# A change to a kernel

A Trainium2 kernel in Tile. Each change is traced through the code before it is run; then its result is given, and at the end why.

## The inputs

From the reference program:

~~~python
D_MODEL = 1024
BATCH = 1
SEQ = 512
DEPTH = 2
GRID_W = 64
CTX_LEN = 256
ALPHA = (2 * DEPTH) ** 0.25
BETA = (8 * DEPTH) ** -0.25
LN_EPS = 1e-6
D_FF = ((math.ceil(8 * D_MODEL / 3) + 255) // 256) * 256
RWKV_HEAD = 64
D_A = 3 * D_MODEL // 4
H_A = D_A // RWKV_HEAD
DECAY_LORA = 64
ICL_LORA = 64
GATE_LORA = 128
GN_EPS = 64e-5
D_B = D_MODEL - D_A
POOL_WINDOWS = (2, 4, 8, 16)
POOL_GROUP = D_B // len(POOL_WINDOWS)
C_RW = 3 * D_A + 2 * DECAY_LORA + 2 * ICL_LORA + GATE_LORA
D_IN_EVEN = C_RW + D_B
NA_HEAD = 64
H_C = D_MODEL // NA_HEAD
NA_KH = 8
NA_KW = 16
N_EVEN = (DEPTH + 1) // 2
N_ODD = DEPTH // 2
kernel_name = 'rwkv7_pool_natten_hybrid_dit'
_drawn_inputs = setup_inputs
def setup_inputs(seed: int = 0) -> dict:
    key = jax.random.key(seed)
    ks = jax.random.split(key, 32)
    D = D_MODEL
    f32 = jnp.float32
    def n(k, shape, s):
        return jax.random.normal(k, shape, f32) * s
    return {
        'x': n(ks[0], (BATCH, SEQ, D), 1.0),
        'c': n(ks[1], (BATCH, D), 1.0),
        'ctx': n(ks[2], (BATCH, CTX_LEN, D), 1.0),
        'c_ctx': n(ks[3], (D,), 1.0),
        'ada_w': n(ks[4], (DEPTH, D, 6 * D), 0.5 * D ** -0.5),
        'ada_b': n(ks[5], (DEPTH, 6 * D), 0.02),
        'ln_g': 1.0 + n(ks[6], (DEPTH, 2, D), 0.05),
        'ln_b': n(ks[7], (DEPTH, 2, D), 0.02),
        'ffn_w1': n(ks[8], (DEPTH, D, D_FF), D ** -0.5),
        'ffn_w3': n(ks[9], (DEPTH, D, D_FF), D ** -0.5),
        'ffn_w2': n(ks[10], (DEPTH, D_FF, D), BETA * D_FF ** -0.5),
        'ev_w_in': n(ks[11], (N_EVEN, D, D_IN_EVEN), D ** -0.5),
        'ev_shift_mu': jax.random.uniform(ks[12], (N_EVEN, 2, C_RW), f32, 0.0, 0.5),
        'ev_w0': jax.random.uniform(ks[13], (N_EVEN, 2, D_A), f32, -6.5, -1.5),
        'ev_w2': n(ks[14], (N_EVEN, 2, DECAY_LORA, D_A), 0.5 * DECAY_LORA ** -0.5),
        'ev_a0': n(ks[15], (N_EVEN, 2, D_A), 0.1),
        'ev_a2': n(ks[16], (N_EVEN, 2, ICL_LORA, D_A), 0.5 * ICL_LORA ** -0.5),
        'ev_g2': n(ks[17], (N_EVEN, GATE_LORA, D_A), GATE_LORA ** -0.5),
        'ev_k_k': 0.85 + n(ks[18], (N_EVEN, D_A), 0.05),
        'ev_k_a': 1.0 + n(ks[19], (N_EVEN, D_A), 0.05),
        'ev_r_k': n(ks[20], (N_EVEN, H_A, RWKV_HEAD), 0.1),
        'ev_lnx_g': 1.0 + n(ks[21], (N_EVEN, D_A), 0.05),
        'ev_lnx_b': n(ks[22], (N_EVEN, D_A), 0.02),
        'ev_pool_w': n(ks[23], (N_EVEN, len(POOL_WINDOWS), POOL_GROUP, POOL_GROUP), POOL_GROUP ** -0.5),
        'ev_pool_scale': 1.0 + n(ks[24], (N_EVEN, D_B), 0.1),
        'ev_w_out': n(ks[25], (N_EVEN, D, D), BETA * D ** -0.5),
        'od_w_in': n(ks[26], (N_ODD, D, 3 * D), D ** -0.5),
        'od_rpb': n(ks[27], (N_ODD, H_C, 2 * NA_KH - 1, 2 * NA_KW - 1), 0.05),
        'od_w_out': n(ks[28], (N_ODD, D, D), BETA * D ** -0.5),
    }
def setup_inputs(seed=0):
    import zlib
    import numpy as np
    out = dict(_drawn_inputs(seed))
    spreads = {}
    factors = {'ctx': 3.487,
     'ada_b': 5.532,
     'ev_w2': 8.0,
     'ev_a0': 8.0,
     'ev_a2': 7.004,
     'ev_k_k': 22.896,
     'ev_k_a': 8.0,
     'ev_r_k': 3.707,
     'ev_lnx_g': 28.449,
     'ev_lnx_b': 64.0,
     'ev_pool_scale': 8.0,
     'od_rpb': 64.0}
    for name, (base, spread) in spreads.items():
        noise = np.random.default_rng([zlib.crc32(name.encode()), seed]).standard_normal(out[name].shape)
        drawn = base * np.exp(spread * noise) if base else spread * noise
        out[name] = __import__('jax').numpy.asarray(drawn.astype(out[name].dtype))
    for name, factor in factors.items():
        out[name] = (out[name] * factor).astype(out[name].dtype)
    return out
~~~

## The kernel

This version passes the check below. Parts that the changes do not touch are left out, as marked.

~~~python
from contextlib import ExitStack, contextmanager, nullcontext
from itertools import islice
from types import SimpleNamespace
import numpy as np
import concourse.bass as bass
import concourse.tile as tile
from concourse import mybir
F32 = mybir.dt.float32
F32R = mybir.dt.float32r
AF = mybir.ActivationFunctionType
ALU = mybir.AluOpType
AX = mybir.AxisListType
PSUM = bass.MemoryType.PSUM
P = 128
NX_, NT_, NS_, NAR_, NA1_, NR_, NY_ = 2, 5, 4, 1, 4, 3, 4
ND_, NK_, NBK_, NGO_, NAW_ = 6, 3, 2, 3, 3
ADA0 = 12
POOL_LO = 1
SETS = 9 * "0123"
STAGES = (
    "cl", "c0", "c1 C0", "c2 C1", "cp", "c3 C2 p9", "c4 C3 p9", "m4", "c5 C4 p9", "free", "m4", "C5 p9 ll", "s14 p18 a20 l0", "s14 p27 a32 l1 L0 l2", "s14 q27 a20 L1 l3 L2", "l4 L3 l5 L4 lp", "gend", "L5", "end",
)
CBG, CAHEAD, CEV, LBG, LAHEAD, LEV_ = 1, 8, 1, 0, 0, 9
CWR_, CWL_ = 3, 3
LATL, KEYL = 9, 0
REST = 1
POOL_S = 0
LEV = dict(c=1, C=2, p=0, s=0, q=1, m=4, a=5, l=5, L=5, X=2)
MIX = (0, 1, 2, 3, 6, 7, 4, 5)
D = 1024
KD = 8
TL, TC = 512, 256
T = TL + TC
NC = T // 64
FF = 22
NP = 6
ALPHA = 4.0 ** 0.25
LN_EPS = 1e-6
GN_EPS = 64e-5
DEC = float(np.exp(-0.5)) * 0.5
V_MU0, V_MU1, V_W0, V_A0, V_KK, V_KA, V_RK, V_LG, V_LB, V_PS, V_AB, V_C = 0, 21, 42, 54, 66, 72, 78, 84, 90, 96, 98, 194
V_NG, V_NB = 210, 242
V_N = 274
C_ID, C_BO, C_BO2, C_SEL, C_KS, C_A12, C_AI, C_MU, C_N = 0, 128, 256, 258, 260, 516, 644, 708, 712
def pieces():
    return ((0, TC, 1), (TC, TL, 0))
def strided(t, dims, offset=0):
    return bass.AP(t.tensor, t.offset + offset, [t.ap[0], *dims])
def chained(*gens):
    for g in gens:
        yield from g
class Kernel:
    def __init__(self, ctx, tc, a, out):
        self.ctx, self.tc, self.nc, self.a, self.out = ctx, tc, tc.nc, a, out
        self.now = 0
        self.ps = {}
        self.const = ctx.enter_context(tc.tile_pool(name="const", bufs=1))
        self.wp = ctx.enter_context(tc.tile_pool(name="wp", bufs=2))
    @contextmanager
    def level(self, level):
        tc, old = self.tc, self.now
        tc.cur_priority += (level - old) * 1000000
        self.now = level
        yield
        tc.cur_priority -= (level - old) * 1000000
        self.now = old
    def bank(self, tag, shape=None):
        t = self.ps[tag].tile([P, 512], F32, name=tag, tag=tag, bufs=self.banks[tag])
        if shape is None:
            return t
        n = int(np.prod(shape))
        names = "abcd"[: len(shape)]
        return t[:, :n].rearrange(
            "p (%s) -> p %s" % (" ".join(names), " ".join(names)), **dict(zip(names, shape))
        )
    def split(self, raw, shape, tag="w", bufs=2, pool=None):
        pool = pool or self.split_pool
        hi = pool.tile(shape, F32R, name=tag + "hi", tag=tag + "hi", bufs=bufs)
        lo = pool.tile(shape, F32R, name=tag + "lo", tag=tag + "lo", bufs=bufs)
        self.nc.scalar.copy(out=hi, in_=raw)
        (self.nc.gpsimd if POOL_LO else self.nc.vector).tensor_tensor(out=lo, in0=raw, in1=hi, op=ALU.subtract)
        return hi, lo
    def weight(self, src, shape):
        raw = self.wp.tile(shape, F32, name="wraw", tag="wraw", bufs=3)
        self.nc.sync.dma_start(out=raw, in_=src)
        return self.split(raw, shape, bufs=2)
    def mm3(self, ps, l, r, first, last, after=None):
        (lh, ll), (rh, rl) = l, r
        mm = self.nc.tensor.matmul
        with self.tc.issue_after(after.ins) if after else nullcontext():
            mm(ps, lhsT=lh, rhs=rh, start=first, stop=False)
        mm(ps, lhsT=lh, rhs=rl, start=False, stop=False)
        self.last = mm(ps, lhsT=ll, rhs=rh, start=False, stop=last)
    def setup(self):
        nc, a = self.nc, self.a
        vec = self.const.tile([P, V_N], F32, name="vec")
        nc.sync.dma_start(out=vec, in_=a.vec)
        cst = self.const.tile([P, C_N], F32, name="cst")
# ... lines 99 to 101 left out
        nh = self.const.tile([P, 16], F32, name="nh")
        nc.vector.memset(nh, -0.5)
        self.nhalf = nh
        self.zero = self.const.tile([P, 256], mybir.dt.bfloat16, name="zero")
        nc.vector.memset(self.zero, 0.0)
        cs = self.const.tile([P, KD, 32], F32, name="cs")
        nc.vector.memset(cs, 0.0)
        cv = vec[:, V_C:V_C + 16].rearrange("p (k i) -> p k i", i=2)
        th = self.const.tile([P, KD, 2], F32, name="th")
        nc.scalar.activation(out=th, in_=cv, func=AF.Tanh, scale=0.5)
        nc.vector.tensor_scalar(out=th, in0=th, scalar1=0.5, scalar2=0.5, op0=ALU.mult, op1=ALU.add)
        nc.vector.tensor_tensor(out=cs[:, :, 0:2], in0=cv, in1=th, op=ALU.mult)
        self.cs = cs
        self.modT = self.const.tile([P, 2, 48, 2], F32, name="modT")
        for i in range(2):
            ab = vec[:, V_AB + 48 * i:V_AB + 48 * i + 48].rearrange("p (w n) -> p w n", n=8)[:, 1::3]
            nc.vector.tensor_scalar(out=ab, in0=ab, scalar1=1.0, scalar2=None, op0=ALU.add)
        om = self.const.tile([P, 21], F32, name="om")
        nc.vector.tensor_tensor(out=om, in0=vec[:, V_MU0:V_MU0 + 21], in1=vec[:, V_MU1:V_MU1 + 21], op=ALU.add)
        nc.vector.tensor_scalar(out=om, in0=om, scalar1=-1.0, scalar2=1.0, op0=ALU.mult, op1=ALU.add)
        self.om = om
        hw = self.const.tile([P, 24], F32, name="hw")
        nc.vector.tensor_scalar(out=hw, in0=vec[:, V_W0:V_W0 + 24], scalar1=0.5, scalar2=None, op0=ALU.mult)
        self.hw0, self.ha0 = hw[:, 0:12], hw[:, 12:24]
        hk = self.const.tile([P, 12], F32, name="hk")
        nc.vector.tensor_scalar(out=hk[:, 0:6], in0=vec[:, V_KA:V_KA + 6], scalar1=0.5, scalar2=None, op0=ALU.mult)
        nc.vector.tensor_scalar(out=hk[:, 6:12], in0=hk[:, 0:6], scalar1=-1.0, scalar2=1.0, op0=ALU.mult, op1=ALU.add)
        self.hka, self.oka = hk[:, 0:6], hk[:, 6:12]
        self.norm_constants()
    def ada_loads(self, groups, new):
        for layer, g in groups:
            for k in range(KD):
                w = new()
                self.nc.sync.dma_start(out=w, in_=self.a.ada_w[layer, g, :, k, :])
                yield w
    def adas(self, groups, bank, new, ahead, out):
        nc = self.nc
        loads = self.ada_loads(groups, new)
        ready = [next(loads) for _ in range(ahead)]
        for layer, g in groups:
            ps = bank()
            for k in range(KD):
                q = k % 4
                w = next(loads, None)
                if w is not None:
                    ready.append(w)
                nc.tensor.matmul(
                    ps[32 * q:32 * q + 32, :], lhsT=self.cs[:, k, :], rhs=ready.pop(0), start=k < 4, stop=k >= 4,
                    tile_position=(0, 32 * q),
                )
                yield 1
            md = out()
            nc.scalar.copy(out=md, in_=ps)
            pt = bank()[:, 0:8].rearrange("p (n i) -> p n i", i=2)
            for n in range(4):
                nc.tensor.matmul(
                    pt[:, n], lhsT=md[:, 128 * n:128 * n + 128], rhs=self.cst[:, C_SEL:C_SEL + 2], start=True, stop=True
                )
            bias = self.vec[:, V_AB + 48 * layer + 4 * g:V_AB + 48 * layer + 4 * g + 4]
            nc.vector.tensor_tensor(
                out=self.modT[:, layer, 4 * g:4 * g + 4, :], in0=pt, in1=bias.unsqueeze(2).broadcast_to([P, 4, 2]), op=ALU.add
            )
            yield 1
    def mod(self, layer, which, k, stream):
        return self.modT[:, layer, which * 8 + k, stream:stream + 1]
    def modulate(self, h, st, pools):
        nc, a = self.nc, self.a
        off, n, _ = pieces()[1 - st]
        nk, parts = KD // len(pools), []
        h[1 - st] = lambda k: tuple(x[:, k % nk, :] for x in parts[k // nk])
        for k in range(KD):
            if k % nk == 0:
                parts.append([pools[k // nk]().tile([P, nk, n], F32R, name=s) for s in ("hhi", "hlo")])
            xt = self.go("xt", n)
            nc.scalar.dma_start(out=xt, in_=a.xT[:, k, off:off + n])
            nc.vector.tensor_scalar(
                out=xt, in0=xt, scalar1=self.mod(0, 1, k, st), scalar2=self.mod(0, 0, k, st), op0=ALU.mult, op1=ALU.add
            )
            hi, lo = h[1 - st](k)
            nc.scalar.copy(out=hi, in_=xt)
            nc.vector.tensor_tensor(out=lo, in0=xt, in1=hi, op=ALU.subtract)
            yield 1
    def project(self, h, src, piece, done):
        off, n, st = piece
        with self.level(self.now - 1):
            w = [self.weight(src[:, 4 * i:4 * i + 4, :], [P, 4, P]) for i in range(2)]
        t = self.bank("g", (n,))
        for k in range(KD):
            wk = tuple(x[:, k % 4, :] for x in w[k // 4])
            self.mm3(t, wk, h[1 - st](k), k == 0, k == KD - 1)
            yield n / T
        with self.level(self.now - 1):
            done(t)
    def shift_mix(self, ft, out):
        nc, v, n = self.nc, self.vec, out.shape[1]
        def done(p):
            nc.scalar.activation(out=out, in_=p, func=AF.Copy, scale=self.om[:, ft:ft + 1])
            for mu, o, i in ((V_MU0, 1, 0), (V_MU1, 0, 1)):
                dst = out[:, o:o + n - 1]
                nc.vector.scalar_tensor_tensor(
                    out=dst, in0=p[:, i:i + n - 1], scalar=v[:, mu + ft:mu + ft + 1], in1=dst, op0=ALU.mult, op1=ALU.add
                )
        return done
    def layer0_mix(self):
        nc, a, tc = self.nc, self.a, self.tc
        dram = lambda n, name, shape: [tc.dram_tile(shape, F32, name="%s%d" % (name, i)) for i in range(n)]
        groups = lambda name, shape: [dram(3, "%s%d_" % (name, p), shape) for p in range(NP)]
        streams = lambda name, n: [[dram(1, "%s%d_%d" % (name, i, w), [P, w])[0] for w in (TL, TC)] for i in range(n)]
        self.mix_d = [dram(3, "mix%d_" % k, [P, 256]) for k in range(KD)]
        self.rkv_d, self.kk_d = streams("rkv", 18), streams("kk", NP)
        self.g_d, self.kds_d = groups("gate", [P, 256]), groups("kds", [P, 256])
        self.pt_d, self.bk_d = groups("pt", [2, P, 4, 65]), groups("bk", [2, P, 2, 4, 64])
        self.ar_d = dram(2, "ar", [2, 16, 64, 64])
        self.td_d = [dram(2, "td%d_" % i, [2, 16, 64, 64]) for i in range(2)]
# ... lines 216 to 218 left out
        pool = lambda st, name, **kw: st.enter_context(tc.tile_pool(name=name, bufs=1, **kw))
        psum = lambda st, name, tags, side="left": st.enter_context(self.psum(name, tags, side))
        C = [Job(self, p, 0) for p in range(0, NP, 2)]
        L = []
# ... lines 223 to 227 left out
        self.right = ExitStack()
        both, first = ExitStack(), ExitStack()
        psum(self.ctx, "psw", "w")
        psum(both, "psc", "cSy")
        last = ExitStack()
        psum(last, "psk", "k")
        psum(first, "psg", "g", "right")
        rp = self.rp = pool(both, "rp")
        self.turns = iter(SETS)
        self.sets = {n: pool(both, "set" + n) for n in "0123"}
        fp = self.fp = self.split_pool = pool(first, "fp", side="right")
        fk = self.fk = pool(last, "fk")
        self.S0 = rp.tile([P, NP, 2, 64], F32, name="S0")
        self.PL = rp.tile([P, NP, NC, 2], F32, name="PL")
        rm = self.rm = fk.tile([P, 4, 65], mybir.dt.bfloat16, name="rm")
        nc.vector.memset(rm, 1.0)
        nc.vector.memset(rm[:, :, 0:1], 0.0)
        with self.level(1):
            z = rp.tile([P, 512], F32, name="z", tag="x", bufs=NX_)
# ... lines 247 to 251 left out
        wslot = lambda: self.wp.tile([P, 512], F32, name="wraw", tag="wraw", bufs=3)
        def new(sets):
            slots = iter(99 * [(n, t) for t in ("lh", "lh", "tok") for n in sets])
            def tile():
                n, t = next(slots)
                return self.sets[n].tile([P, 512], F32, name="aw", tag=t, bufs=4 if t == "lh" else 2)
            return tile
        for _ in self.adas([(0, g) for g in range(4)], lambda: self.bank("g"), new("0123"), 16, wslot):
            pass
        fc = ExitStack()
        self.lp = fk, pool(fc, "fc", side="right")
        h = [None, None]
        for _ in self.modulate(h, 1, [lambda: self.lp[1]]):
            pass
        ada = self.adas([(0, g) for g in range(4, ADA0)], lambda: self.bank("g"), wslot, 2, wslot)
        cx, lt = pieces()
        later = chained(*(j.prep() for j in L[:1]))
        prep, chain = chained(*(j.prep() for j in C)), chained(*(chained(j.chain(), j.readouts()) for j in C))
        gemm = dict(
            cl=lambda: self.loras(h, cx), ll=lambda: self.loras(h, lt), cp=lambda: self.pools(h, cx), lp=lambda: self.pools(h, lt)
        )
        for p in range(NP):
            gemm["c%d" % p] = lambda p=p: self.gemm(h, p, cx)
            gemm["l%d" % p] = lambda p=p: self.gemm(h, p, lt)
            gemm["C%d" % p] = lambda p=p: self.keys(p, (0,))
            gemm["L%d" % p] = lambda p=p: self.keys(p, (1, 2))
        mod = self.modulate(h, 0, [lambda: fp, lambda: pool(first, "fl", side="right")])
        work = {"m": mod, "a": ada, "p": prep, "s": chain, "q": later}
        cost = dict(cl=8, ll=16, cp=5.3, lp=10.7, a=9, p=28.4, s=14)
        for line in STAGES:
            parts, rest, total = [], [], 0
            for item in line.split():
                kind, lev = item[0], LEV.get(item[0])
                if item == "gend":
                    first.close()
                    psum(self.ctx, "pss", "s", "right")
                    sp = pool(self.right, "sp", side="right")
                elif item == "end":
                    last.close()
                    psum(self.ctx, "psv", "v", "right")
                    self.yp = pool(both, "yp")
                    sp = sp, pool(self.right, "sq", side="right")
                elif item == "free":
                    fc.close()
                elif kind in work:
                    parts.append((lev, islice(work[kind], int(item[1:])), int(item[1:])))
                elif kind in "cC":
                    parts.append((lev, gemm[item](), cost.get(item, 8 if kind == "c" else 2)))
                else:
                    rest.append(self.at(lev, gemm[item]()))
                    total += cost.get(item, 16 if kind == "l" else 4)
            if rest:
                parts.append((5, chained(*rest), total * REST))
            self.emit(*parts)
        for g in (ada, prep, chain, later):
            left = len(list(g))
            assert not left, left
        with self.level(8):
            self.context(*sp)
        for i in range(NP):
            parts = [(0, L[i].chain(), 12)]
            if i + 1 < NP:
                parts.append((2, L[i + 1].prep(), 28))
            if i > 1 and i % 2 == 0:
                parts.append((2, L[i - 1].readouts(), 4))
            self.emit(*parts)
        for _ in L[NP - 1].readouts():
            pass
        both.close()
    def loras(self, h, piece):
        nc, a = self.nc, self.a
        for i in range(3):
            t = self.lora[piece[2]][i] = self.lp[piece[2]].tile([P, piece[1]], F32, name="lora", tag="lora", bufs=3)
            yield from self.project(h, a.w_in[18 + i], piece, self.shift_mix(18 + i, t))
            if i == 0:
                nc.scalar.activation(out=t, in_=t, func=AF.Tanh)
            if i == 2:
                nc.scalar.activation(out=t, in_=t, func=AF.Tanh, scale=0.5)
                nc.vector.tensor_scalar(out=t, in0=t, scalar1=0.5, scalar2=0.5, op0=ALU.mult, op1=ALU.add)
    def keys(self, p, groups):
        nc, a, V, fp = self.nc, self.a, self.nc.vector, self.fk
        tile = lambda nm, l=64: fp.tile([P, 4, l], F32, name=nm, tag="de", bufs=ND_)
        flat = lambda t: t.rearrange("p c l -> p (c l)")
        tt = lambda o, x, y, op=ALU.mult: V.tensor_tensor(out=o, in0=x, in1=y, op=op)
        lw = fp.tile([P, 3, 128], F32, name="lw", tag="lw", bufs=1)
        nc.sync.dma_start(out=lw, in_=a.lora[p])
        for g in groups:
            low = [by_group(l, g) for l in zip(*self.lora)]
            k, kk, r = (fp.tile([P, 4, 64], F32, name=n, tag="kr", bufs=NK_) for n in ("k", "kk", "r"))
# ... lines 341 to 343 left out
            for d in range(2):
                dv = slice(None, None, -1) if d else slice(None)
                o65 = slice(64, 0, -1) if d else slice(1, 65)
                rows = slice(64 * d, 64 * d + 64)
                ps = self.bank("k", (2, 4, 64))
                for i in range(2):
                    nc.tensor.matmul(flat(ps[:, i]), lhsT=lw[rows, i, :], rhs=low[i][rows], start=True, stop=True)
                q, bk = tile("q", 65), fp.tile([P, 2, 4, 64], F32, name="bk", tag="bkd", bufs=NBK_)
                V.memset(q[:, :, 0:1], 0.0)
# ... lines 353 to 385 left out
    def go(self, name, n=T):
        return self.fp.tile([P, n], F32, name=name, tag="go", bufs=NGO_)
    def gemm(self, h, p, piece):
# ... lines 389 to 392 left out
        def project(ft, name):
            t = self.go(name, n)
            yield from self.project(h, a.w_in[ft], piece, self.shift_mix(ft, t))
            nc.sync.dma_start(out=self.rkv_d[ft][st], in_=t)
            return t
# ... lines 398 to 402 left out
        with self.level(self.now - 1):
# ... lines 404 to 406 left out
            nr = self.rp.tile([P, 2 * nt], F32, name="nr", tag="nr", bufs=2)
# ... lines 408 to 420 left out
    def pools(self, h, piece):
        for g in range(2):
            yield from self.project(h, self.a.w_in[21 + g], piece, self.pool_tile(g, piece))
    def at(self, level, gen):
        while True:
            with self.level(level):
                c = next(gen, None)
            if c is None:
                return
            yield c
    def emit(self, *parts):
        live = [[level, iter(g), n, 0.0] for level, g, n in parts if n]
        while live:
            e = min(live, key=lambda e: e[3] / e[2])
            with self.level(e[0]):
                c = next(e[1], None)
            if c is None:
                live.remove(e)
            else:
                e[3] += c
    @contextmanager
    def psum(self, name, tags, side="left"):
        with self.tc.tile_pool(name=name, bufs=1, space=PSUM, side=side) as ps:
            for t in tags:
                self.ps[t] = ps
            yield
    def pool_tile(self, g, piece):
        nc, a, vec = self.nc, self.a, self.vec
        V = nc.vector
        off, n, _ = piece
        pooled = self.go("pooled", n)
        nc.sync.dma_start(out=pooled, in_=a.inv_count[g][:, off:off + n])
        pw = self.rp.tile([P, 64], F32, name="pw", tag="pw", bufs=1)
        nc.sync.dma_start(out=pw, in_=a.pool_w[g])
        def done(ps):
            W = n + 16
# ... lines 457 to 482 left out
    def norm_constants(self):
        nc, cp = self.nc, self.const
        self.ones = cp.tile([P, P], F32, name="ones")
        nc.vector.memset(self.ones, 1.0 / D)
        lng, lnb = (self.vec[:, v:v + 32].rearrange("p (w k) -> p w k", k=KD) for v in (V_NG, V_NB))
        self.ab = cp.tile([P, 4, 2, KD], F32, name="ab")
        for i, v in enumerate((lng, lnb)):
            nc.vector.tensor_scalar(out=self.ab[:, :, i], in0=v, scalar1=ALPHA, scalar2=None, op0=ALU.mult)
        self.lng, self.lnb = lng, lnb
        self.AB = cp.tile([P, 3, 2, KD, 2], F32, name="AB")
    def join_norm(self, i):
        V = self.nc.vector
        layer, sh = ((0, 3), (1, 0), (1, 3))[i]
        m = lambda w: self.modT[:, layer, 8 * w:8 * w + 8, :]
        wide = lambda t: t.unsqueeze(2).broadcast_to([P, KD, 2])
        A, B = self.AB[:, i, 0], self.AB[:, i, 1]
        V.tensor_tensor(out=A, in0=m(sh + 1), in1=wide(self.lng[:, i]), op=ALU.mult)
        V.tensor_tensor(out=B, in0=m(sh + 1), in1=wide(self.lnb[:, i]), op=ALU.mult)
        V.tensor_tensor(out=B, in0=B, in1=m(sh), op=ALU.add)
    def context(self, wide, pool):
        f = self.cx = Flow(self, pool, "c", 0, TC, 1, "s", CBG, wide=wide, slots=dict(t=3, ln=4, f=2, wraw=CWR_, whi=3, wlo=CWL_))
        f.load()
        f.mix()
        self.join_norm(0)
        for part in (f.mixer_out(0, self.a.w_out, MIX), f.ffn(0, pool, 5, 6)):
            for _ in part:
                pass
    def context_keys(self, pool, after):
# ... lines 511 to 514 left out
        for m in range(KD):
            kc = tuple(pool.tile([P, TC], F32R, name="kc%s%d" % (s, m)) for s in ("hi", "lo"))
# ... lines 517 to 521 left out
        self.vc = pool.tile([P, 2, D], F32, name="vc")
        yield from self.value_tiles(f, lambda t, cs: self.vc[:, t, cs], lambda: self.bank("v"))
    def value_tiles(self, f, dst, bank):
        nc, a = self.nc, self.a
        for half in range(2):
            cs = slice(512 * half, 512 * half + 512)
            banks = [bank() for _ in range(f.n // P)]
            for k in range(KD):
                w = f.weight(a.wv[k, :, cs], [P, 512])
                for t, b in enumerate(banks):
                    self.mm3(b, tuple(x[:, k, P * t:P * t + P] for x in f.h), w, k == 0, k == KD - 1)
                    yield 1
            for t, b in enumerate(banks):
                (nc.vector.tensor_copy if t % 2 else nc.scalar.copy)(out=dst(t, cs), in_=b)
    def values(self, ap, f):
        nc = self.nc
        v = ap.tile([P, 4, D], F32, name="v")
        vs = ap.tile([P, 3, D], F32, name="vs")
        yield from self.value_tiles(f, lambda t, cs: v[:, t, cs], lambda: self.next_bank())
        for t in range(3):
            nc.sync.dma_start(out=vs[0:64, t, :], in_=v[64:128, t, :])
            nc.sync.dma_start(out=vs[64:128, t, :], in_=v[0:64, t + 1, :])
        self.v = v, vs
    def next_bank(self):
        self.turn += 1
        return self.bank("yw"[self.turn % 2])
    def queries(self, ap, f, m):
        nc, a = self.nc, self.a
        V = nc.vector
        new = lambda nm, n: [ap.tile([P, n], F32R, name=nm + s, tag=nm + s, bufs=2) for s in ("hi", "lo")]
        q, k = self.qk[m] = new("q", TL), new("k", TL)
        for j, src in enumerate((a.wq, a.wk)):
            ps = self.bank("w", (TL,))
# ... lines 555 to 561 left out
    def attention(self, ap, f, m, o):
        nc, a = self.nc, self.a
        V, mm = nc.vector, nc.tensor.matmul
        v, vs = self.v
        (q, k), kc, vc = self.qk[m], self.kc[m], self.vc
        bm = []
        for j in range(2):
            run = ap.tile([P, 272], F32, name="run", tag="run", bufs=2)
            for hf in range(2):
                off = 16 + (2 * m + j) * 480 + 8 * hf
                src = bass.AP(a.rpb.tensor, a.rpb.offset + off, [[32, 8], [1, 8], [1, 272]])
                nc.sync.dma_start(out=run[64 * hf:64 * hf + 64, :], in_=src)
            b = ap.tile([P, 3, 256], F32, name="bm", tag="bm", bufs=3)
            for ty in range(3):
                nc.gpsimd.tensor_tensor(out=b[:, ty], in0=run[:, 8 * ty:8 * ty + 256], in1=self.mask[:, ty], op=ALU.add)
            bm.append(b)
        po = self.bank("s", (4, P))
        for cb in range(4):
# ... lines 580 to 582 left out
            for j in range(2):
                hd = slice(64 * j, 64 * j + 64)
                ps = self.bank("y")
                lq = tuple(x[hd, cb * P:cb * P + P] for x in q)
                self.mm3(ps[:, 0:256], lq, tuple(x[hd, 64 * gs:64 * gs + 256] for x in k), True, True)
                self.mm3(ps[:, 256:512], lq, tuple(x[hd, :] for x in kc), True, True)
                loc = ps[:, 0:256].rearrange("p (g r c) -> p g r c", g=4, r=8)
                V.tensor_tensor(
                    out=loc, in0=loc, in1=bm[j][:, ty, ::-1].rearrange("p (r g c) -> p g r c", g=4, r=8), op=ALU.add
                )
                mx = ap.tile([P, 2], F32, name="mx", tag="mx", bufs=4)
                V.tensor_reduce(out=mx[:, 0:1], in_=ps, axis=AX.X, op=ALU.max, negate=True)
                s = f.tmp("s")
                nc.scalar.activation(out=s, in_=ps, func=AF.Exp, bias=mx[:, 0:1], accum_out=mx[:, 1:2])
# ... lines 597 to 599 left out
                for i in range(4):
                    nc.tensor.transpose(out=pt[:, i, :], in_=s[:, i * P:i * P + P], identity=self.ident)
                sT[j] = f.tmp("sT", "ln").rearrange("p (i t) -> p i t", i=4)
                nc.scalar.copy(out=sT[j], in_=pt)
                yield 1
            for i in range(4):
                for j in range(2):
                    if i < 2:
                        src = v[:, gs // 2 + i] if gs % 2 == 0 else vs[:, gs // 2 + i]
                    else:
                        src = vc[:, i - 2]
                    hc = slice((2 * m + j) * 64, (2 * m + j) * 64 + 64)
                    mm(po[64 * j:64 * j + 64, cb, :], lhsT=src[:, hc], rhs=sT[j][:, i, :], start=i == 0, stop=i == 3)
            if cb % 2:
                cs = slice(P * cb - P, P * cb + P)
                done = po[:, cb - 1:cb + 1].rearrange("p c t -> p (c t)")
                if m < KD - 1:
                    nc.scalar.copy(out=o[:, m, cs], in_=done)
                else:
                    hi, lo = f.act(m)
                    nc.scalar.copy(out=hi[:, cs], in_=done)
                    V.tensor_tensor(out=lo[:, cs], in0=done, in1=hi[:, cs], op=ALU.subtract)
    def mixed(self, f, o):
        for k in range(KD - 1):
            hi, lo = f.act(k)
            self.nc.scalar.copy(out=hi, in_=o[:, k, :])
            self.nc.vector.tensor_tensor(out=lo, in0=o[:, k, :], in1=hi, op=ALU.subtract)
            yield 1
    def latents(self, right):
        nc, a, tc, ctx = self.nc, self.a, self.tc, self.ctx
        self.turn = 0
        pool = lambda st, name, side="left": st.enter_context(tc.tile_pool(name=name, bufs=1, side=side))
# ... lines 632 to 634 left out
        ctx.enter_context(psl)
        f = Flow(self, pool(ctx, "lp"), "l", TC, TL, 0, "ywywy", LBG, dict(t=3, ln=4, f=2, whi=3, wlo=3))
        f.load()
        f.mix()
        run = lambda g: [None for _ in g]
        with self.level(LATL):
            run(f.mixer_out(0, a.w_out, MIX))
        with ExitStack() as st:
            gp = pool(st, "gp")
            new = lambda: gp.tile([P, 512], F32, name="aw", tag="aw", bufs=NAW_)
            md = lambda: gp.tile([P, 512], F32, name="md", tag="aw", bufs=NAW_)
            self.emit((LATL, f.ffn(0, gp, 4, 5), 528), (LATL, self.adas([(1, g) for g in range(12)], lambda: self.bank("v"), new, NAW_ - 1, md), 150))
            last = self.last
            self.join_norm(1)
            self.join_norm(2)
            with self.level(KEYL):
                run(self.context_keys(kv, last))
            run(f.normed(1))
        right.close()
        with ExitStack() as st:
            ap = pool(st, "ap")
            self.mask = ap.tile([P, 3, 256], F32, name="mask")
            nc.scalar.dma_start(out=self.mask, in_=a.mask)
            self.qk = [None] * KD
            o = ap.tile([P, KD, TL], F32, name="o")
            run(self.values(ap, f))
            run(self.queries(ap, f, 0))
            for m in range(KD):
                parts = [(0, self.attention(ap, f, m, o), 8)]
                if m + 1 < KD:
                    parts.append((0, self.queries(ap, f, m + 1), 16))
                else:
                    parts.append((0, self.mixed(f, o), 7))
                self.emit(*parts)
        run(f.mixer_out(2, a.w_out1))
        run(f.ffn(1, pool(ctx, "gp1"), 11, 16))
        run(f.normed(3, True))
    def run(self):
        self.setup()
        self.layer0_mix()
        self.latents(self.right)
class Flow:
    def __init__(self, kern, pool, prefix, off, n, stream, banks, bg, slots, wide=None):
        self.K, self.nc, self.pool, self.prefix = kern, kern.nc, pool, prefix
        self.ahead, self.ev = (CAHEAD, CEV) if stream else (LAHEAD, LEV_)
        self.off, self.n, self.stream, self.banks, self.bg = off, n, stream, banks, bg
        self.slots, self.turn, self.halves = slots, 0, []
        self.lo = kern.nc.gpsimd if stream else kern.nc.vector
        wide = self.wide = wide or pool
        self.xz = wide.tile([P, KD, n], F32, name=prefix + "xz")
        self.h = tuple(wide.tile([P, KD, n], F32R, name=prefix + s) for s in ("hhi", "hlo"))
    def tmp(self, name, tag="t"):
        return self.pool.tile([P, self.n], F32, name=name, tag=self.prefix + tag, bufs=self.slots[tag])
    def bank(self, n=None):
        self.turn += 1
        n = n or self.n
        if len(self.banks) > 1:
            return self.K.bank(self.banks[self.turn % len(self.banks)], (n,))
        if not self.halves:
            self.halves.append(self.K.bank(self.banks, (2, 256)))
        return self.halves[0][:, self.turn % 2, 0:n]
    def load(self):
        nc = self.nc
        for k in range(KD):
            nc.sync.dma_start(out=self.xz[:, k, :], in_=self.K.a.xp[:, k, self.off:self.off + self.n])
            nc.gpsimd.tensor_scalar(
                out=self.xz[:, k, :], in0=self.xz[:, k, :], scalar1=ALPHA, scalar2=0.0, op0=ALU.mult, op1=ALU.add
            )
    def act(self, k):
        return tuple(x[:, k, :] for x in self.h)
    def weight(self, src, shape):
        tile = lambda s, t: self.wide.tile(shape, t, name="w" + s, tag=self.prefix + "w" + s, bufs=self.slots["w" + s])
        with self.K.level(self.ahead):
            return self.fetch(tile, src, shape)
    def fetch(self, tile, src, shape):
        raw = tile("raw", F32) if self.stream else self.K.wp.tile(shape, F32, name="wraw", tag="wraw", bufs=3)
        hi, lo = tile("hi", F32R), tile("lo", F32R)
        self.nc.sync.dma_start(out=raw, in_=src)
        self.nc.scalar.copy(out=hi, in_=raw)
        self.lo.tensor_tensor(out=lo, in0=raw, in1=hi, op=ALU.subtract)
        return hi, lo
    def column(self, ps, src, nk, act, order=None, after=None):
        w, order = {}, order or range(nk)
        for k in order:
            i = k // 4
            if i not in w:
                w[i] = self.weight(src[:, 4 * i:min(4 * i + 4, nk), :], [P, min(4, nk - 4 * i), P])
            self.K.mm3(ps, tuple(x[:, k % 4, :] for x in w[i]), act(k), k == order[0], k == order[-1], after)
            yield 1
    def gated(self, layer, which, m, ps):
        z = self.xz[:, m, :]
        self.nc.vector.scalar_tensor_tensor(
            out=z, in0=ps, scalar=self.K.mod(layer, which, m, self.stream), in1=z, op0=ALU.mult, op1=ALU.add
        )
    def sums(self, m):
        K, nc = self.K, self.nc
        V, G = nc.vector, nc.gpsimd
        tt = lambda o, x, y, op, e=V: e.tensor_tensor(out=o, in0=x, in1=y, op=op)
        z = [self.xz[:, k, :] for k in range(KD)]
        if m == 0:
            pm = self.bank()
            nc.tensor.matmul(pm, lhsT=K.ones, rhs=z[0], start=True, stop=True)
            s = self.tmp("s", "ln")
            nc.scalar.mul(out=s, in_=pm, mul=float(KD))
# ... lines 739 to 750 left out
    def normed(self, i, last=False):
        K, nc, n = self.K, self.nc, self.n
        V, G = nc.vector, nc.gpsimd
# ... lines 754 to 757 left out
        mu, sv = self.tmp("mu", "ln"), self.pool.tile([P, 2, nt], F32, name="sv", tag=self.prefix + "sv", bufs=1)
# ... lines 759 to 802 left out
    def mixer_out(self, i, src, order=None):
        layer = i // 2
        for m in range(KD):
            ps = self.bank()
            yield from self.column(ps, src[m], KD, self.act, order)
            with self.K.level(self.ev):
                self.gated(layer, 2, m, ps)
            with self.K.level(self.bg):
                self.sums(m)
        with self.K.level(self.bg):
            yield from self.normed(i)
# ... lines 814 to 826 left out
    def ffn(self, layer, gp, per, bufs):
        K, nc, n, a = self.K, self.nc, self.n, self.K.a
        for f0 in range(0, FF, per):
            fs = range(f0, min(f0 + per, FF))
            g = {}
            for f in fs:
                pl = [self.bank() for _ in range(2)]
                for ps, src in zip(pl, (a.w1, a.w3)):
                    yield from self.column(ps, src[layer, f], KD, self.act)
                g[f] = gp.tile([P, 2, n], F32R, name="g", tag=self.prefix + "g", bufs=bufs)
                with K.level(self.ev):
                    sl = self.tmp("sl", "f")
                    nc.scalar.activation(out=sl, in_=pl[0], func=AF.Silu)
                    nc.vector.tensor_tensor(out=sl, in0=sl, in1=pl[1], op=ALU.mult)
                    nc.scalar.copy(out=g[f][:, 0], in_=sl)
                    nc.vector.tensor_tensor(out=g[f][:, 1], in0=sl, in1=g[f][:, 0], op=ALU.subtract)
            for m in range(KD):
                ps = self.bank()
                yield from self.column(ps, a.w2[layer, m][:, fs[0]:fs[-1] + 1, :], len(fs), lambda k: (g[f0 + k][:, 0], g[f0 + k][:, 1]))
                with K.level(self.ev):
                    self.gated(layer, 5, m, ps)
                if fs[-1] == FF - 1:
                    with K.level(self.bg):
                        self.sums(m)
class Job:
    def __init__(self, kern, pair, sg, after=None):
        self.K, self.nc, self.pair, self.sg, self.after = kern, kern.nc, pair, sg, after
        self.hd = [slice(0, 64), slice(64, 128)]
        self.v = "v" if sg else "w"
    def m(self, l, nm, shape, n=1):
        return self.sets[l].tile([P, *shape], F32, name=nm, tag=nm, bufs=n)
    def x(self, nm, shape):
        return self.K.rp.tile([P, *shape], F32, name=nm, tag="x", bufs=NX_)
    def t(self, nm, shape):
        return self.K.rp.tile([P, *shape], F32, name=nm, tag="t", bufs=NT_)
    def s(self, nm, shape=(4, 64)):
        return self.K.rp.tile([P, *shape], F32, name=nm, tag="s", bufs=NS_)
    def prep(self):
        self.sets = []
        yield from self.head()
        yield from self.inverse()
    def head(self):
        K, nc, hd = self.K, self.nc, self.hd
        V = nc.vector
        self.turn = K.jobs % 2
        K.jobs += 1
        self.AR = K.rp.tile([P, 16, 64], F32, name="AR", tag="AR", bufs=NAR_)
# ... lines 874 to 877 left out
        ST = self.ST = [K.rp.tile([P, 2, 4, 2, 64], F32, name="ST", tag="ST", bufs=4) for h in range(2)]
# ... lines 879 to 925 left out
    def evac(self, out, in_, act):
        if act:
            self.nc.scalar.copy(out=out, in_=in_)
        else:
            self.nc.vector.tensor_copy(out, in_)
    def scores(self, l, d, bk):
        K, nc, hd, cst = self.K, self.nc, self.hd, self.K.cst
        V, LH = nc.vector, self.LH[l][d]
        tt = lambda o, x, y, op=ALU.mult: V.tensor_tensor(out=o, in0=x, in1=y, op=op)
        m_ks = cst[:, C_KS + 128 * d:C_KS + 128 * d + 128].unsqueeze(1)
        if d == 0:
            self.RB[l], self.A1[l] = self.m(l, "RB", (8, 64)), K.rp.tile([P, 8, 64], F32, name="A1", tag="A1", bufs=NA1_)
        us, du = slice(8 * l + 4 * d, 8 * l + 4 * d + 4), slice(4 * d, 4 * d + 4)
        ps = [K.bank("w", (4, 128)) for _ in range(2)]
# ... lines 940 to 968 left out
    def inverse(self):
        K, nc, hd, cst = self.K, self.nc, self.hd, self.K.cst
        V = nc.vector
# ... lines 972 to 987 left out
        Z = K.rp.tile([P, 8, 8], F32, name="Z", tag="Z", bufs=1)
        pv = pr.rearrange("p (t j s) -> p t j s", t=8, j=4)
        for half in range(2):
# ... lines 991 to 993 left out
        for half in range(2):
# ... lines 995 to 999 left out
        TT = self.TT = [self.m(l, "TT", (8, 64)) for l in range(2)]
        for src, t, dst in ((X, td[0], Tm), (XT, td[1], TT)):
# ... lines 1002 to 1007 left out
        mm = nc.tensor.matmul
# ... lines 1009 to 1012 left out
        def s1(g):
            px = K.bank(self.v, (8, 64))
            for u, h in uh:
                mm(px[hd[h], u, :], lhsT=A1[g][hd[h], u, :], rhs=Tm[g][hd[h], u, :], start=True, stop=True)
            X1[g] = self.t("X1", (8, 64))
            nc.scalar.copy(out=X1[g], in_=px)
        def s2(g):
            p1 = K.bank(self.v, (8, 32))
            for u, h in uh:
                mm(p1[lo[h], u, :], lhsT=TT[g][lo[h], u, 0:32], rhs=X1[g][lo[h], u, 0:32], start=True, stop=True,
                   tile_position=(64 * h, 64 * h))
            for h in range(2):
                V.tensor_tensor(out=Tm[g][lo[h], :, 0:32], in0=Tm[g][lo[h], :, 0:32], in1=p1[lo[h]], op=ALU.subtract)
        def s3(g):
            p2 = K.bank(self.v, (8, 64))
            for u, h in uh:
                mm(p2[hd[h], u, :], lhsT=X1[g][hd[h], u, :], rhs=TT[g][hd[h], u, :], start=True, stop=True)
            V.tensor_tensor(out=TT[g], in0=TT[g], in1=p2, op=ALU.subtract)
        def s4(g):
            p3 = K.bank(self.v, (8, 32))
            for u, h in uh:
                mm(p3[up[h], u, :], lhsT=A1[g][lo[h], u, 32:64], rhs=Tm[g][lo[h], u, 0:32], start=True, stop=True,
                   tile_position=(64 * h, 64 * h + 32))
            for h in range(2):
                nc.scalar.copy(out=Tm[g][up[h], :, 0:32], in_=p3[up[h]])
        def s5(g):
            p4 = K.bank(self.v, (8, 32))
            for u, h in uh:
                mm(p4[lo[h], u, :], lhsT=Tm[g][up[h], u, 0:32], rhs=TT[g][up[h], u, 32:64], start=True, stop=True,
                   tile_position=(64 * h + 32, 64 * h))
            for h in range(2):
                nc.scalar.mul(out=TT[g][lo[h], :, 32:64], in_=p4[lo[h]], mul=-1.0)
# ... lines 1045 to 1048 left out
    def chain(self):
        K, nc, hd, p, sg = self.K, self.nc, self.hd, self.pair, self.sg
        V = nc.vector
        LH, TOK, RB, TT, ST = self.LH, self.TOK, self.RB, self.TT, self.ST
        mm = nc.tensor.matmul
# ... lines 1054 to 1056 left out
        for si in range(4):
# ... lines 1058 to 1061 left out
            g = K.rp.tile([P, 2, 2, 64], F32, name="g", tag="g", bufs=2)
# ... lines 1063 to 1102 left out
            for d in range(2):
                key = p, grp(d, sg)
                if key not in K.Y:
                    own = sg and p == 2
                    K.Y[key] = (K.yp if own else K.rp).tile([P, 2, 4, 64], F32, name="Y", tag="Y", bufs=2)
# ... lines 1108 to 1113 left out
    def readouts(self):
        K, nc, hd, rp = self.K, self.nc, self.hd, self.K.rp
        V = nc.vector
        tt = lambda o, x, y, op=ALU.mult: V.tensor_tensor(out=o, in0=x, in1=y, op=op)
        tile = lambda nm: rp.tile([P, 4, 64], F32, name=nm, tag="ro", bufs=NR_)
        for l, g in [(l, g) for g in ((1, 2) if self.sg else (0,)) for l in range(2)]:
            p = self.pair + l
            col = lambda base: K.vec[:, base + p:base + p + 1]
            flat = lambda t: t.rearrange("p c l -> p (c l)")
            kds, v, gt = tile("kds"), tile("v"), tile("gt")
            for t, src in ((kds, K.kds_d[p][g]), (v, by_group(K.rkv_d[12 + p], g)), (gt, K.g_d[p][g])):
                nc.sync.dma_start(out=flat(t), in_=src)
            y = K.Y[self.pair, g][:, l]
            st = rp.tile([P, 4, 6], F32, name="st", tag="st", bufs=2)
            mv = rp.tile([P, 4, 2], F32, name="mv", tag="mv", bufs=2)
            for c in range(4):
                V.bn_stats(out=st[:, c, :], in_=y[:, c, :])
            for c in range(4):
                V.bn_aggr(out=mv[:, c, :], in_=st[:, c, :])
            V.tensor_scalar(out=mv[:, :, 1], in0=mv[:, :, 1], scalar1=GN_EPS, scalar2=None, op0=ALU.add)
            nc.gpsimd.tensor_tensor(out=mv[:, :, 1], in0=mv[:, :, 1], in1=K.nhalf[:, 0:4], op=ALU.pow)
            for c in range(4):
                V.tensor_scalar(
                    out=y[:, c, :], in0=y[:, c, :], scalar1=mv[:, c, 0:1], scalar2=mv[:, c, 1:2], op0=ALU.subtract, op1=ALU.mult
                )
            pt = K.bank("w", (2, 4, 64))
            nc.tensor.matmul(flat(pt[:, 0]), lhsT=K.cst[:, C_BO:C_BO + 128], rhs=flat(kds), start=True, stop=True)
            for n in range(2):
                nc.tensor.transpose(
                    out=flat(pt[:, 1, 2 * n:2 * n + 2]), in_=flat(y[:, 2 * n:2 * n + 2]), identity=K.ident
                )
            tt(v, v, pt[:, 0])
            z = tile("z")
            for q in range(2):
                for h in range(2):
                    nc.scalar.activation(
                        out=z[hd[h], q::2], in_=pt[hd[q], 1, h::2], func=AF.Identity,
                        scale=col(V_LG)[hd[h]], bias=col(V_LB)[hd[h]],
                    )
            nc.gpsimd.tensor_tensor(out=z, in0=z, in1=v, op=ALU.add)
            tt(z, z, gt)
            nc.gpsimd.dma_start(out=K.mix_d[p][g], in_=flat(z))
            yield 1
def grp(d, q):
    return (q, (0, 2, 1)[q])[d]
def rev(s):
    return 3 - s if s < 4 else 15 - s
def by_group(streams, g):
    return streams[0][:, 256 * g - 256:256 * g] if g else streams[1]
# ... lines 1163 to 1180 left out
def _inv_count():
    out = np.zeros((2, P, T), np.float32)
    for i, w in enumerate((2, 4, 8, 16)):
        for off, n, _ in pieces():
            t = np.arange(n)
            cnt = np.clip(t + w // 2, 0, n) - np.clip(t - w // 2, 0, n)
            out[i // 2, 64 * (i % 2):64 * (i % 2) + 64, off:off + n] = (1.0 / cnt).astype(np.float32)
    return out
def _mask():
    out = np.zeros((P, 3, 8, 32), np.float32)
    for ty, (c0, k0) in enumerate(((0, 0), (16, 8), (48, 32))):
        for h in range(2):
            for c in range(8):
                col = c0 + 8 * h + c
                s = min(max(col - 8, 0), 48)
                kc = k0 + np.arange(32)
                out[64 * h + c:64 * h + 64:8, ty] = np.where((kc >= s) & (kc < s + 16), 0.0, -1e30)
    return out.reshape(P, 3, 256)[:, :, ::-1]
def layout(x, c, ctx, c_ctx, ada_w, ada_b, ln_g, ln_b, ffn_w1, ffn_w3, ffn_w2, ev_w_in, ev_shift_mu, ev_w0, ev_w2,
           ev_a0, ev_a2, ev_g2, ev_k_k, ev_k_a, ev_r_k, ev_lnx_g, ev_lnx_b, ev_pool_w, ev_pool_scale, ev_w_out,
           od_w_in, od_rpb, od_w_out):
    A = np.asarray
# ... lines 1203 to 1216 left out
        ada_w=A(ada_w).reshape(2, KD, P, 12, 512).transpose(0, 3, 2, 1, 4),
# ... lines 1218 to 1230 left out
def kernel(**inputs):
# ... lines 1232 to 1235 left out
    args = {
        n: nc.dram_tensor(n, v.shape, mybir.dt.from_np(v.dtype), kind="ExternalInput").ap() for n, v in arrays.items()
    }
    out = nc.dram_tensor("out", (P, KD, TL), F32, kind="ExternalOutput").ap()
# ... lines 1240 to 1246 left out
~~~

## The check

Each version is built for the chip and then run in the instruction-level simulator with its race detector on. The run must end, and the outputs must be finite and agree with the reference within bounds. A version can fail by a data race, a semaphore race, a deadlock, NaN or inf, wrong values, a read of memory that it has not written, or a refusal by the build. The simulator fills memory that was never written with NaN and refuses most reads of bytes that still belong to an earlier tile. Tile gives a tile its slot at its first write; tiles of one tag take their slots in the order in which the code first writes them, while other ready work may be reordered; a deadlock over slots is found when the kernel is built.

## Change 1, to the kernel above

~~~diff
--- before.py
+++ after.py
@@ -13,12 +13,12 @@
 PSUM = bass.MemoryType.PSUM
 P = 128
 NX_, NT_, NS_, NAR_, NA1_, NR_, NY_ = 2, 5, 4, 1, 4, 3, 4
-ND_, NK_, NBK_, NGO_, NAW_ = 6, 3, 2, 3, 3
+ND_, NK_, NBK_, NGO_, NAW_ = 6, 3, 2, 3, 4
 ADA0 = 12
 POOL_LO = 1
 SETS = 9 * "0123"
 STAGES = (
-    "cl", "c0", "c1 C0", "c2 C1", "cp", "c3 C2 p9", "c4 C3 p9", "m4", "c5 C4 p9", "free", "m4", "C5 p9 ll", "s14 p18 a20 l0", "s14 p27 a32 l1 L0 l2", "s14 q27 a20 L1 l3 L2", "l4 L3 l5 L4 lp", "gend", "L5", "end",
+    "cl", "c0", "c1 C0", "c2 C1", "cp", "c3 C2 p9", "c4 C3 p9", "m4", "c5 C4 p9", "free", "m4", "C5 p9 ll", "s14 p18 a11 l0", "s14 p27 a18 l1 L0 l2", "s14 q27 a11 L1 l3 L2", "l4 L3 l5 L4 lp", "gend", "L5", "end",
 )
 CBG, CAHEAD, CEV, LBG, LAHEAD, LEV_ = 1, 8, 1, 0, 0, 9
 CWR_, CWL_ = 3, 3
@@ -128,28 +128,42 @@
         nc.vector.tensor_scalar(out=hk[:, 6:12], in0=hk[:, 0:6], scalar1=-1.0, scalar2=1.0, op0=ALU.mult, op1=ALU.add)
         self.hka, self.oka = hk[:, 0:6], hk[:, 6:12]
         self.norm_constants()
-    def ada_loads(self, groups, new):
+    def ada_loads(self, groups, new, half):
         for layer, g in groups:
-            for k in range(KD):
-                w = new()
-                self.nc.sync.dma_start(out=w, in_=self.a.ada_w[layer, g, :, k, :])
-                yield w
-    def adas(self, groups, bank, new, ahead, out):
+            src = self.a.ada_w[layer, g]
+            for part in ([slice(256 * i, 256 * i + 256) for i in range(2)] if half else [slice(0, 512)]):
+                step = 2 if half else 1
+                for k in range(0, KD, step):
+                    w = new()
+                    wv = w.rearrange("p (k c) -> p k c", k=step)
+                    self.nc.sync.dma_start(out=wv, in_=src[:, k:k + step, part])
+                    yield wv
+    def adas(self, groups, bank, new, ahead, out, half=False):
         nc = self.nc
-        loads = self.ada_loads(groups, new)
+        loads = self.ada_loads(groups, new, half)
         ready = [next(loads) for _ in range(ahead)]
+        count, step = (2, 2) if half else (4, 1)
         for layer, g in groups:
             ps = bank()
-            for k in range(KD):
-                q = k % 4
-                w = next(loads, None)
-                if w is not None:
-                    ready.append(w)
-                nc.tensor.matmul(
-                    ps[32 * q:32 * q + 32, :], lhsT=self.cs[:, k, :], rhs=ready.pop(0), start=k < 4, stop=k >= 4,
-                    tile_position=(0, 32 * q),
-                )
-                yield 1
+            for part in ([slice(256 * i, 256 * i + 256) for i in range(2)] if half else [slice(0, 512)]):
+                for k in range(0, KD, 4):
+                    while len(ready) < count:
+                        ready.append(next(loads))
+                    w = [ready.pop(0) for _ in range(count)]
+                    first = None
+                    for q in (3, 2, 1, 0):
+                        with self.tc.issue_after(first.ins) if first else nullcontext():
+                            mm = nc.tensor.matmul(
+                                ps[32 * q:32 * q + 32, part], lhsT=self.cs[:, k + q, :], rhs=w[q // step][:, q % step, :],
+                                start=k == 0, stop=k > 0, tile_position=(0, 32 * q),
+                            )
+                        first = first or mm
+                    while len(ready) < ahead:
+                        l = next(loads, None)
+                        if l is None:
+                            break
+                        ready.append(l)
+                    yield 2 if half else 4
             md = out()
             nc.scalar.copy(out=md, in_=ps)
             pt = bank()[:, 0:8].rearrange("p (n i) -> p n i", i=2)
@@ -263,7 +277,7 @@
         h = [None, None]
         for _ in self.modulate(h, 1, [lambda: self.lp[1]]):
             pass
-        ada = self.adas([(0, g) for g in range(4, ADA0)], lambda: self.bank("g"), wslot, 2, wslot)
+        ada = self.adas([(0, g) for g in range(4, ADA0)], lambda: self.bank("g"), wslot, 2, wslot, True)
         cx, lt = pieces()
         later = chained(*(j.prep() for j in L[:1]))
         prep, chain = chained(*(j.prep() for j in C)), chained(*(chained(j.chain(), j.readouts()) for j in C))
@@ -643,7 +657,7 @@
             gp = pool(st, "gp")
             new = lambda: gp.tile([P, 512], F32, name="aw", tag="aw", bufs=NAW_)
             md = lambda: gp.tile([P, 512], F32, name="md", tag="aw", bufs=NAW_)
-            self.emit((LATL, f.ffn(0, gp, 4, 5), 528), (LATL, self.adas([(1, g) for g in range(12)], lambda: self.bank("v"), new, NAW_ - 1, md), 150))
+            self.emit((LATL, f.ffn(0, gp, 4, 5), 528), (LATL, self.adas([(1, g) for g in range(12)], lambda: self.bank("v"), new, NAW_, md), 150))
             last = self.last
             self.join_norm(1)
             self.join_norm(2)
~~~

### Trace

1. The diff, hunk by hunk.
 - Constants: `NAW_` goes 3→4, which is the `bufs` of tag "aw" in pool `gp`. The `STAGES` counts go from a20/a32/a20 to a11/a18/a11.
 - `ada_loads` takes `half`. It writes a [P,512] tile through a `[P, step, 512/step]` view.
 - `adas` takes weights in batches of `count`, issues four matmuls in order q=3,2,1,0 behind an `issue_after`, refills `ready` up to `ahead`, and yields 2 or 4.
 - The layer-0 second call passes `half=True` (tag "wraw", 3 slots, ahead 2).
 - The `latents` call passes `ahead=NAW_` in place of `NAW_ - 1`. Its loads and `md` both use tag "aw", and its PSUM tag is "v".

2. Shapes of the half path. `layout` gives `ada_w` as (2, 12, P, KD, 512), so `src` is [P, 8, 512]. With step 2, `src[:, 0:2, 0:256]` is [P,2,256], and `w.rearrange("p (k c) -> p k c", k=2)` is also [P,2,256]. The loads run k=0,2,4,6 for columns 0:256, then the same for 256:512. The consumer at k=0 pops two tiles: q=3 reads `w[1][:, 1, :]`, which holds k=3, against `cs[:, 3, :]`; q=0 reads `w[0][:, 0, :]`, k=0. At k=4 the next two tiles give k=4..7. With step 1 the view is [P,1,512] and `w[q][:, 0, :]` is [P,512]. Every index pairs correctly, and each byte read was filled by its own DMA.

3. Does the second column half clear the first half's sums? Each q writes PSUM partitions 32q..32q+31, its own quadrant. For part 1, `start=k == 0` clears the has_written bits of the whole 2 KiB bank in that quadrant. The Trainium skill (PSUM page) states that only bits are cleared, not data. Part 0 already has its second addend (k=4..7, `stop=k > 0`) when part 1 starts, and TensorE matmuls complete in program order. No later matmul adds to part 0, so its data stands. The four quadrants all come from row tile 0, column tiles 32q; the four open groups share no quadrant.

4. Stage counts. One half group yields 2 parts × 2 batches + 1 = 5 items, so 8 groups give 40. The stages take 11+18+11 = 40. The old total, 20+32+20 = 72, is 8×9. The check `assert not left` therefore holds. In `emit` each batch adds 2 against n=11, so the generator's progress runs about 1.8 times too fast and its last items come after the other parts end. That moves work later in the code without losing any; `modT` of layer 0 is first read for those groups in `context`, which follows.

5. Slots in the first call (tags lh and tok of four sets). The first 16 loads take 12 lh tiles and 4 tok tiles, against 4×4 = 16 and 4×2 = 8 slots. Afterwards four are popped and read before four more are written, so at most 16 are pending. `out` is `wslot`, a different tag. This closes.

6. Slots in the second call ("wraw", 3 slots). `ready` holds 2 on entry; both are popped, four matmuls read them, then 2 are refilled. Across a yield 2 are pending, and the third slot serves a `weight` raw tile, which `split` reads at once. At group end, 2 pending + `md` = 3. The passing version also left 2 pending after each pop, and 3 is exactly what the tag has.

7. Slots in the `latents` call ("aw", now 4 slots, ahead 4, count 4). By hand:
 - Start: `ready = [next(loads) for _ in range(ahead)]` gives A0..A3, filling 4 slots.
 - Group 0, k=0: A0..A3 are popped and read by four matmuls; the refill writes A4..A7 into the slots those matmuls release.
 - Group 0, k=4: A4..A7 are popped and read; `while len(ready) < ahead` runs again before the yield and writes B0..B3, the first four tiles of group 1. All 4 slots now belong to B0..B3.
 - Then `md = out()` and `nc.scalar.copy(out=md, in_=ps)`: `md` is the fifth tile of tag "aw" that must be live.

 Question: can a slot come free for `md`? B0..B3 are read only by group 1's k=0 matmuls, which come later in the code.

8. Could those matmuls run ahead of `md`, as reordered ready work? They write group 1's `ps = bank()`, a tile of tag "v". Before it, the code makes `pt = bank()[:, 0:8]`, also tag "v", first written by the matmul with `lhsT=md[:, 128 * n:128 * n + 128]`. Tiles of one tag are first written in code order, so group 1's `ps` cannot be written until `pt` is. `pt` needs `md`, `md` needs a slot held by B0..B3, and those are released only by the matmuls into group 1's `ps`. The cycle is closed whatever the number of "v" banks, which the printed lines omit. Could `md` instead take its slot before B0..B3? They share its tag and precede it in the code, so no.

9. Did the old numbers leave room? With 3 slots and ahead 2, each trip appended one and popped one, so at group end 2 were pending and `md` was the third. The new figures give 4 pending + 1 = 5 against 4.

10. Remaining places. `issue_after` only adds edges from q=2,1,0 to q=3 on the same engine, in code order, so no cycle arises there. `self.last` is set in `mm3` alone and is untouched. `gp` grows by 512×4 = 2048 bytes per partition; the whole SBUF total cannot be formed from the printed lines.

11. Weighing. The half path, quadrants, counts and the first two slot budgets close. The one fault is the "aw" cycle at the end of the first layer-1 group; it depends on no schedule and should be found while the kernel is built. A space refusal over 2 KiB is only a remote possibility. The forecast is a deadlock over slots.

Verdict before the run: it deadlocks (chance of passing: 4 in 100).

### Result

The version deadlocked.

~~~text
DeadlockException: Deadlock detected!
Tile md_14877 (needed by I-14878, InstTensorCopy from kernel.py::168) is waiting for a slot of tag 'aw' of pool 'gp' (bufs=4); all of that tag's slots are held by aw_14795, aw_14797, aw_14799, aw_14801.
Tile whi_17949 (needed by I-17952, InstTensorCopy from kernel.py::727) is waiting for a slot of tag 'cwhi' of pool 'sp' (bufs=3); all of that tag's slots are held by whi_17891, whi_17909, whi_17931.
Tile wraw_18010 (needed by I-18013, InstDMACopy from kernel.py::726) is waiting for a slot of tag 'cwraw' of pool 'sp' (bufs=3); all of that tag's slots are held by wraw_17948, wraw_17970, wraw_17988.
Tile whi_18568 (needed by I-18571, InstTensorCopy from kernel.py::727) is waiting for a slot of tag 'lwhi' of pool 'lp' (bufs=3); all of that tag's slots are held by whi_18514, whi_18532, whi_18550.
Tile wraw_18621 (needed by I-18624, InstDMACopy from kernel.py::726) is waiting for a slot of tag 'wraw' (without tag= or offset=, a tile's tag is its name) of pool 'wp' (bufs=3); all of that tag's slots are held by wraw_18567, wraw_18585, wraw_18603.
If the tiles on a line above must be live at the same time, raise bufs= for their tag or give some of them another tag.
  line 1254, in kernel: with tile.TileContext(nc, schedule_with_timeline_sim=True) as tc:
~~~

## Trying a fix

Step 7 found this fault. In the message `md_14877` waits on tag 'aw' of pool 'gp' (bufs=4), held by aw_14795, aw_14797, aw_14799 and aw_14801, its B0..B3. The 'cwhi', 'cwraw', 'lwhi' and 'wraw' lines belong to later work. A repair must leave `md` one slot.

~~~diff
--- before.py
+++ after.py
@@ -658,5 +658,5 @@
             new = lambda: gp.tile([P, 512], F32, name="aw", tag="aw", bufs=NAW_)
             md = lambda: gp.tile([P, 512], F32, name="md", tag="aw", bufs=NAW_)
-            self.emit((LATL, f.ffn(0, gp, 4, 5), 528), (LATL, self.adas([(1, g) for g in range(12)], lambda: self.bank("v"), new, NAW_, md), 150))
+            self.emit((LATL, f.ffn(0, gp, 4, 5), 528), (LATL, self.adas([(1, g) for g in range(12)], lambda: self.bank("v"), new, NAW_ - 1, md), 150))
             last = self.last
             self.join_norm(1)
~~~

With `ahead` at 3, three tiles are pending at a group's end and `md` is the fourth. The next batch's `while len(ready) < count` asks for its fourth tile after `md`, whose slot the `pt` matmuls release without needing that tile. Batches of four stay, and no space is added. What remains is a fault the deadlock hid, above all the two column halves sharing one bank in the half path, where queue order must hold. Chance of passing: 86 in 100.

The patched version passed the check.

The run confirms that three pending tiles plus `md` fit the four "aw" slots and that no second fault stops the build or shows in the simulator; the patched version was not run on a chip. The patch cures the fault. It gives up the fourth tile fetched ahead: each batch asks for that tile only when it begins. The batches of four, `NAW_` at 4 and the half path stay.

## Why change 1 failed

The deciding rules come from Tile: a tag has a fixed number of slots, and tiles of one tag are first written in code order. Prefetched tiles and `md` share one tag, so the prefetched tiles still pending must be fewer than its slots wherever `md` is written. Before the change `NAW_ - 1` left that slot free.

On a chip. The build stops while the instructions are being ordered, so no program exists and nothing reaches a chip.

The trace in hindsight. Steps 7 and 8 decided it. Step 5 is right, but it counts tags only for the first 16 loads. Since `slots` keeps cycling, a later run of 16 pending tiles can be 8 "lh" and 8 "tok", which still fits the 16 and 8 slots. Step 2 took the `ada_w` shape from a printed line of `layout`; the full function is partly left out. The passing run settles that the larger "aw" tag brings no space refusal. It also bears out step 6: the patched version keeps 2 pending + `md` in the 3 "wraw" slots, as the kernel before the change did.

To carry over. When a prefetch depth or the slot count of its tag changes, count the tiles still pending at each point where another tile of that tag is first written, above all at the end of a group. Pending tiles whose reads must wait for that tile keep their slots, so they have to leave one for it.
